# A change to a kernel

A Trainium2 kernel in raw Bass. Each change is traced through the code before it is run; then its result is given, and at the end why.

## The inputs

From the reference program:

~~~python
D_MODEL = 1024
BATCH = 1
SEQ = 256
DEPTH = 2
GRID_W = 64
HEAD_DIM = 128
ATTN_WIDTH = D_MODEL
N_HEADS = ATTN_WIDTH // HEAD_DIM
N_KV_HEADS = 2
GROUP = N_HEADS // N_KV_HEADS
KV_WIDTH = N_KV_HEADS * HEAD_DIM
Q_BLOCK = 128
ROPE_THETA = 10000.0
ROPE_HALF = HEAD_DIM // 2
POOL_WINDOWS = (2, 4, 8, 16)
N_POOL_GROUPS = 4
POOL_WIDTH = D_MODEL // 2
POOL_GROUP_DIM = POOL_WIDTH // N_POOL_GROUPS
IN_COLS = ATTN_WIDTH + 2 * KV_WIDTH + POOL_WIDTH + 2 * D_MODEL
N_PEER_HEADS = 8
PEER_QUERY_DIM = 512
SUBKEY_DIM = PEER_QUERY_DIM // 2
N_KEYS = 128
N_EXPERTS = N_KEYS * N_KEYS
PEER_TOPK = 16
TOKEN_BLOCK = 128
N_ADA = 6
EPS = 1e-6
DEPTH_2 = 4
N_MIXERS = 3
HEAD_DIM_2 = 64
ROT_DIM = HEAD_DIM_2 // 4
ROPE_THETA_2 = 500000.0
NORM_EPS = 1e-6
D_FF = 4 * D_MODEL
DIFF_HEADS = D_MODEL // (2 * HEAD_DIM_2)
DIFF_QK_WIDTH = DIFF_HEADS * 2 * HEAD_DIM_2
DIFF_V_DIM = 2 * HEAD_DIM_2
DIFF_IN = 2 * DIFF_QK_WIDTH + DIFF_HEADS * DIFF_V_DIM
DENSE_Q_BLOCK = 128
MOBA_TOPK = 3
def setup_inputs(seed=0):
    out = dict(first_inputs(seed))
    for name, value in second_inputs(seed + 1).items():
        if name != "x":
            out[name + "_2"] = value
    return out
def setup_inputs(seed=0):
    import zlib
    import numpy as np
    out = dict(_drawn_inputs(seed))
    spreads = {}
    factors = {'q_norm_w': 8.0,
     'k_norm_w': 8.0,
     'pool_scale': 2.972,
     'mlp_norm_g_2': 3.204,
     'diff_lam_q2_2': 4.059,
     'diff_subln_g_2': 3.852,
     'swa_b_in_2': 25.668,
     'swa_sinks_2': 18.377,
     'final_norm_g_2': 7.86}
    for name, (base, spread) in spreads.items():
        noise = np.random.default_rng([zlib.crc32(name.encode()), seed]).standard_normal(out[name].shape)
        drawn = base * np.exp(spread * noise) if base else spread * noise
        out[name] = __import__('jax').numpy.asarray(drawn.astype(out[name].dtype))
    for name, factor in factors.items():
        out[name] = (out[name] * factor).astype(out[name].dtype)
    return out
~~~

## The kernel

This version passes the check below. Parts that the changes do not touch are left out, as marked.

~~~python
from contextlib import ExitStack
import concourse.bass as bass
import numpy as np
from concourse import mybir
F32 = mybir.dt.float32
I32 = mybir.dt.int32
U32 = mybir.dt.uint32
ALU = mybir.AluOpType
ACT = mybir.ActivationFunctionType
AX = mybir.AxisListType.X
P = 128
D = 1024
S = 256
NT = S // P
KC = D // P
UC = 512
RING = 4
DEPTH = 2
EPS = 1e-6
N_ADA = 6
HD1 = 128
NQ1, NKV1 = 8, 2
NPG = 4
PH = 8
NKEY = 128
NEXP = NKEY * NKEY
TOPK = 16
GB = 8
DB = 4
V0 = GB + 2 * NT * TOPK
LANDED = 16 * PH * NT * TOPK // GB
DEPTH2 = 4
HD2 = 64
ROT = 16
D_FF = 4096
SWA_IN = 1280
NSWA = 4
POOL_WINDOWS = (2, 4, 8, 16)
CONSTS = [("ident", 128), ("cos", 128), ("sin", 128), ("zero", 512), ("causal", 512),
          ("band", 512), ("pool", 2048), ("inv", 8), ("iota", 16)]
COFF = {}
CW = 0
# ... lines 43 to 47 left out
    def put(name, a):
        lo, hi = COFF[name]
        t[:, lo:hi] = a.reshape(P, hi - lo)
# ... lines 51 to 64 left out
        lo = np.clip(tok - w // 2, 0, S)
# ... lines 66 to 72 left out
class Mixer:
    def __init__(self, nsub, join, width, vcol, kshare, vshare, nblk, scale, mask):
        self.nsub, self.join, self.width, self.vcol = nsub, join, width, vcol
        self.kshare, self.vshare, self.nblk, self.scale, self.mask = kshare, vshare, nblk, scale, mask
        self.nout = nsub // join
    def score_operands(self, s):
        if self.nsub == 8:
            return s, 8 + s // self.kshare, 0, 128
        c = s % 2
        return s // 2, 8 + s // self.kshare, 64 * c, 64 * c + 64
    def v_at(self, o):
        c = self.vcol + self.width * (o // self.vshare)
        return c, c + self.width
GQA = Mixer(8, 1, 128, 1280, 4, 4, 10, 128.0 ** -0.5, "zero")
DIFF = Mixer(16, 2, 128, 2048, 2, 1, 16, 0.125, "causal")
MOBA = Mixer(16, 1, 64, 2048, 2, 1, 16, 0.125, "causal")
SWA = Mixer(16, 1, 64, 1152, 8, 8, 10, 0.125, "band")
MIXERS2 = [DIFF, MOBA, SWA, DIFF]
LAM_INIT = [0.8 - 0.6 * float(np.exp(-0.3 * i)) for i in range(DEPTH2)]
class Counts:
    def __init__(self):
        self.unit = 0
        self.lin = 0
        self.tr = 0
        self.norm = 0
        self.xn = 0
        self.x = 0
        self.sc = 0
        self.out = 0
        self.slot = [0] * RING
    def next_slot(self):
        s = self.unit % RING
        self.unit += 1
        self.slot[s] += 1
        return s, 16 * self.slot[s]
# ... lines 108 to 114 left out
def program(nc, T, out):
    with ExitStack() as ctx:
        def sb(name, shape, dt=F32):
            return ctx.enter_context(nc.sbuf_tensor(name, shape, dt))
        def sem(name):
            return ctx.enter_context(nc.semaphore(name))
        ctx.enter_context(nc.allow_non_contiguous_dma(reason="small parameter vectors"))
        const = sb("const", [P, CW])
        def cst(name):
            lo, hi = COFF[name]
            return const[:, lo:hi]
        ident = cst("ident")
# ... lines 127 to 130 left out
        proj = sb("proj", [P, NT, 4096])
        ring = sb("ring", [P, RING, KC, UC])
        vbuf = sb("vbuf", [P, GB, D])
        rowb = sb("rowb", [P, 2, D])
        prow = sb("prow", [P, P])
        pcol = sb("pcol", [P, P])
        modc = sb("modc", [P, 48])
        cact = sb("cact", [P, KC])
        aff = sb("aff", [P, 4, KC])
        wrow = sb("wrow", [P, 4, P])
        st = sb("st", [P, 64])
# ... lines 142 to 165 left out
        lin = ctx.enter_context(nc.psum_tensor("lin", [P, 4, 512], F32))
        psT = ctx.enter_context(nc.psum_tensor("psT", [P, 2, 512], F32))
        psS = ctx.enter_context(nc.psum_tensor("psS", [P, 2, 512], F32))
# ... lines 169 to 176 left out
        skn = ring[:, 2, 0:2, :].rearrange("p j (q d) -> p j q d", q=2)
        diag = ring[:, 3, 0, :].rearrange("p (b n) -> p b n", b=DB)
        mixw = vbuf[:, 7, 512:1024].rearrange("p (g n) -> p g n", g=NPG)
        gdiag = vbuf[:, 7, 128:384].rearrange("p (g n) -> p g n", g=2)
        sc2 = xn[:, :, :].rearrange("p t (b n) -> p (t b) n", n=256)
        bias_row = vbuf[:, 0:2, :].rearrange("p a d -> p (a d)")
        aT = proj[:, 0, :].rearrange("p (b f s) -> p b f s", b=4, s=S)
        s_const = sem("const_loaded")
        s_par = sem("params_loaded")
        s_poolw = sem("pool_weights_loaded")
        ld = [sem(f"ring_slot_loaded{i}") for i in range(RING)]
# ... lines 188 to 195 left out
        lin_used = sem("linear_copied")
        p_tr = sem("params_transposed")
        p_col = sem("params_in_columns")
        s_cact = sem("c_activated")
        s_ada = sem("ada_done")
        s_mod = sem("mod_ready")
        s_gd = sem("gate_diag_ready")
        s_gb = sem("gate_rows_done")
        s_gbc = sem("gate_rows_copied")
        qk_ready = sem("qk_ready")
        hn_sq = sem("head_norm_mean_ready")
        hn_rs = sem("head_norm_rstd_ready")
        sc_done = sem("scores_done")
        sc_used = sem("scores_copied")
        sm_max = sem("score_max_ready")
# ... lines 211 to 253 left out
        waits_met = sem("waits_met")
        cleared = [ld, sk_ld, [s_par, s_poolw, x_ready, n_sq, n_rec, n_rstd,
                   xn_ready, tr_done, tr_used, lin_done, lin_used, p_tr, p_col, s_cact, s_ada,
                   s_mod, s_gd, s_gb, s_gbc, qk_ready, hn_sq, hn_rs, sc_done, sc_used, sm_max,
                   ex_done, pn_done, pt_copied, pt_done, pv_done, pv_used, pl_mm, pl_cp, tok_ready,
                   merged_ready, xf_ready, sk_done, sk_used, q_done, q_used, ps_done, ps_used,
                   idx_ready, u_free, v_free, h_ready, gate_ready, gelu_ready, w_ready,
                   dg_done, y_open, up_done, rl_done, a_done, a_free, dchain, achain]]
        def wait_loop(eng, s, value, alone=False):
            eng.wait_ge(s, value)
            if alone and not isinstance(value, int):
                eng.sem_inc(waits_met, 1)
        def layer_end(eng, l):
            eng.sem_inc(arrive, 1)
            wait_loop(eng, go, l + 1)
        block = ctx.enter_context(nc.Block())
        @block.sync
        def _(sp):
            sp.dma_start(const[:, :], T["consts"]).then_inc(s_const, 16)
            sp.dma_start(x[:, :, :], T["x"][0].rearrange("(t p) d -> p t d", p=P)).then_inc(s_const, 16)
            used = []
            def unit(C, src, used_up, kc=KC, cols=UC):
                n = C.unit
                slot, _ = C.next_slot()
                if n >= RING:
                    sp.wait_ge(*used[n - RING])
                used.append(used_up)
                dst = ring[:, slot, :, :].rearrange("p k n -> p (k n)")[:, 0:kc * cols]
                sp.dma_start(dst.rearrange("p (k n) -> p k n", k=kc), src).then_inc(ld[slot], 16)
            def cols_of(w, lo, n):
                return w.rearrange("(k p) n -> p k n", p=P)[:, :, lo:lo + n]
            with sp.Fori(0, DEPTH) as l:
                C = Counts()
                used.clear()
                sp.dma_start(prow[0:48, :], T["ada_b"][l].rearrange("(r j) -> r j", j=P)).then_inc(s_par, 16)
                sp.dma_start(prow[48:56, :], T["norm_mix_w"][l].rearrange("(r j) -> r j", j=P)).then_inc(s_par, 16)
                sp.dma_start(prow[56:64, :], T["norm_ffn_w"][l].rearrange("(r j) -> r j", j=P)).then_inc(s_par, 16)
                sp.dma_start(prow[64:72, :], T["c"].rearrange("a (r j) -> (a r) j", j=P)).then_inc(s_par, 16)
                sp.dma_start(prow[72:76, :], T["pool_scale"][l].rearrange("(r j) -> r j", j=P)).then_inc(s_par, 16)
                sp.dma_start(wrow[:, 0, :], T["q_norm_w"][l].rearrange("(a d) -> a d", a=1).to_broadcast([P, HD1])).then_inc(s_par, 16)
                sp.dma_start(wrow[:, 1, :], T["k_norm_w"][l].rearrange("(a d) -> a d", a=1).to_broadcast([P, HD1])).then_inc(s_par, 16)
                sp.dma_start(mixw[:, :, :], T["pool_mix_w"][l].rearrange("g c d -> c g d")).then_inc(s_par, 16)
                for n in range(N_ADA * D // UC):
                    unit(C, cols_of(T["ada_w"][l], n * UC, UC), (s_ada, n + 1))
                sp.dma_start(poolw, T["w_pool_o"][l].rearrange("(k p) n -> p k n", p=P)).then_inc(s_poolw, 16)
                for n in range(8):
                    unit(C, cols_of(T["w_in"][l], n * UC, UC), (lin_done, n + 1))
# ... lines 301 to 304 left out
                def head_loads(h, j, first):
                    if first:
                        sp.wait_ge(lin_done, 14)
                    else:
                        wait_loop(sp, q_done, h - 1)
                    sp.dma_start(ring[:, j, :, :], cols_of(T["w_query"][l], h * UC, UC)
                                 if isinstance(h, int) else
                                 T["w_query"][l].rearrange("(k p) (h n) -> h p k n", p=P, n=UC)[h]).then_inc(ld[j], 16)
                    if not first:
                        wait_loop(sp, sk_done, h - 1)
                    sp.dma_start(skn[:, j, :, :], T["sub_keys"][l].rearrange("h q n d -> h n q d")[h]).then_inc(sk_ld[j], 16)
# ... lines 316 to 320 left out
                sp.wait_ge(x_ready, 2)
                wait_loop(sp, arrive, 4 * l + 4, alone=True)
                for group in cleared:
                    for s in group:
                        sp.sem_clear(s)
                sp.sem_inc(go, 1)
            C = Counts()
            used.clear()
            sp.dma_start(rowb[:, 0, :], T["final_norm_w"].rearrange("(a d) -> a d", a=1).to_broadcast([P, D])).then_inc(s_par, 16)
            sp.dma_start(rowb[:, 1, :], T["final_norm_g_2"].rearrange("(a d) -> a d", a=1).to_broadcast([P, D])).then_inc(s_par, 16)
            sp.dma_start(prow[0:32, :], T["attn_norm_g_2"].rearrange("l (r j) -> (l r) j", j=P)).then_inc(s_par, 16)
            sp.dma_start(prow[32:64, :], T["mlp_norm_g_2"].rearrange("l (r j) -> (l r) j", j=P)).then_inc(s_par, 16)
            sp.dma_start(posi[:, :], T["positions_2"].rearrange("a (t p) -> p (a t)", p=P)).then_inc(s_par, 16)
            sp.dma_start(wrow[:, 0:2, :], T["diff_subln_g_2"].rearrange("(a l) d -> a l d", a=1).to_broadcast([P, 2, P])).then_inc(s_par, 16)
            sp.dma_start(sinks[:, :], T["swa_sinks_2"].to_broadcast([P, 16])).then_inc(s_par, 16)
            sp.dma_start(bias_row[:, 0:SWA_IN], T["swa_b_in_2"].to_broadcast([P, SWA_IN])).then_inc(s_par, 16)
            for i, m in enumerate(MIXERS2):
                slot = i // 3
                if m is DIFF:
                    if slot:
                        sp.wait_ge(lam_x, 1)
                    for v, name in enumerate(("q1", "k1", "q2", "k2")):
                        sp.dma_start(lamv[:, v, :], T[f"diff_lam_{name}_2"][slot:slot + 1, :].to_broadcast([P, HD2])).then_inc(lam_e, 16)
                w_in, w_o, n_in, cols = {0: (T["diff_w_in_2"], T["diff_w_out_2"], 6, UC),
                                         1: (T["moba_w_in_2"], T["moba_w_out_2"], 6, UC),
# ... lines 346 to 356 left out
                def up_load(n):
                    unit(C, up[n], (up_done, ub + n + 1))
                def down_load(n):
                    unit(C, down[n], (a_free, ub + n + 3), kc=4, cols=D)
# ... lines 361 to 382 left out
        def _(pe):
            def tr_group(C, srcs):
                if C.tr >= 2:
                    pe.wait_ge(tr_used, C.tr - 1)
                for n, src in enumerate(srcs):
                    mm = pe.transpose(psT[:, C.tr % 2, n * P:(n + 1) * P], src, ident)
                mm.then_inc(tr_done, 1)
                C.tr += 1
            def tr_all(C, buf):
                for k in range(0, KC, 2):
                    tr_group(C, [buf[:, t, (k + b) * P:(k + b + 1) * P] for b in range(2) for t in range(NT)])
            def norm(C):
                C.norm += 1
                C.xn += 2
                pe.wait_ge(xn_ready, C.xn)
                tr_all(C, xn)
            def linear(C, lhs, kc, rhs, cols):
                pair = 2 * (C.lin % 2)
                if C.lin >= 2:
                    pe.wait_ge(lin_used, C.lin - 1)
                for t in range(NT):
                    for k in range(kc):
                        mm = pe.matmul(lin[:, pair + t, 0:cols], lhs[:, k, t * P:(t + 1) * P], rhs[:, k, :],
                                       start=(k == 0), stop=(k == kc - 1))
                C.lin += 1
                return mm.then_inc(lin_done, 1)
            def linear_units(C, lhs, n, cols=UC):
                for _ in range(n):
                    slot, landed = C.next_slot()
                    pe.wait_ge(ld[slot], landed)
                    w = ring[:, slot, :, :].rearrange("p k n -> p (k n)")[:, 0:KC * cols].rearrange("p (k n) -> p k n", k=KC)
                    linear(C, lhs, KC, w, cols)
            def attention(C, m):
                pe.wait_ge(lin_used, C.lin)
                tr0 = C.tr
                if C.tr:
                    pe.wait_ge(tr_used, C.tr)
                for b in range(0, m.nblk, 2):
                    srcs = []
                    for blk in (b, b + 1):
                        for t in range(NT):
                            if m is SWA and blk >= 8:
                                srcs.append(xn[:, t, (blk - 8) * P:(blk - 7) * P])
                            else:
                                srcs.append(proj[:, t, blk * P:(blk + 1) * P])
                    tr_group(C, srcs)
                pe.wait_ge(tr_used, C.tr)
                for i in range(m.nsub + 2 * m.join):
                    if i < m.nsub:
                        g = C.sc + i
                        qb, kb, lo, hi = m.score_operands(i)
                        if g >= 2:
                            pe.wait_ge(sc_used, g - 1)
                        for t in range(NT):
                            mm = pe.matmul(psS[:, g % 2, t * S:(t + 1) * S], qkT[lo:hi, qb, t * P:(t + 1) * P],
                                           qkT[lo:hi, kb, :], start=True, stop=True)
                        mm.then_inc(sc_done, 1)
                    if i % m.join == 0 and 0 <= i // m.join - 1 < m.nout:
                        o = i // m.join - 1
                        g = C.out + o
                        pe.wait_ge(pn_done, g + 1)
                        if g >= 2:
                            pe.wait_ge(pt_copied, g - 1)
                        for kt in range(NT):
                            for t in range(NT):
                                mm = pe.transpose(psT[:, g % 2, kt * S + t * P:kt * S + (t + 1) * P],
                                                  pr[:, g % 2, t, kt * P:(kt + 1) * P], ident)
                        mm.then_inc(pt_done, 1)
                    if i % m.join == 0 and 0 <= i // m.join - 2:
                        values(C, m, i // m.join - 2)
                C.sc += m.nsub
                C.out += m.nout
            def values(C, m, o):
                g = C.out + o
                pe.wait_ge(pt_copied, g + 1)
                if g >= 2:
                    pe.wait_ge(pv_used, g - 1)
                a, b = m.v_at(o)
                for t in range(NT):
                    for kt in range(NT):
                        mm = pe.matmul(lin[:, g % 2, t * m.width:(t + 1) * m.width],
                                       pT[:, g % 2, kt, t * P:(t + 1) * P], proj[:, kt, a:b],
                                       start=(kt == 0), stop=(kt == NT - 1))
                mm.then_inc(pv_done, 1)
            pe.wait_ge(s_const, 32)
            with pe.Fori(0, DEPTH) as l:
                C = Counts()
                pe.wait_ge(s_par, 128)
                pe.transpose(psT[:, 0, 0:76], prow[0:76, :], ident[0:76, 0:76]).then_inc(p_tr, 1)
                pe.wait_ge(s_cact, 1)
                for n in range(N_ADA * D // UC):
                    slot, landed = C.next_slot()
                    pe.wait_ge(ld[slot], landed)
                    for j in range(4):
                        col = 4 * n + j
                        for k in range(KC):
                            mm = pe.matmul(psS[:, 0, col:col + 1], ring[:, slot, k, j * P:(j + 1) * P], cact[:, k:k + 1],
                                           start=(k == 0), stop=(k == KC - 1))
                    mm.then_inc(s_ada, 1)
                for n in range(2 * KC):
                    pe.wait_ge(s_gd, n + 1)
                    b = n // 4 % 4
                    pe.matmul(lin[:, n // 4, (n % 4) * P:(n % 4 + 1) * P], vbuf[:, 7, 0:P], gdiag[:, n % 2, :],
                              start=True, stop=True).then_inc(s_gb, 1)
                pe.wait_ge(s_gbc, 1)
                C.tr = 0
                norm(C)
                pe.wait_ge(tr_used, C.tr)
                for n in range(8):
                    slot, landed = C.next_slot()
                    pe.wait_ge(ld[slot], landed)
                    linear(C, xT, KC, ring[:, slot, :, :], UC)
                pe.wait_ge(qk_ready, 1)
                attention(C, GQA)
                pe.wait_ge(pt_copied, C.out)
# ... lines 498 to 513 left out
                for n in range(2):
                    slot, landed = C.next_slot()
                    pe.wait_ge(ld[slot], landed)
                    linear(C, xT, KC, ring[:, slot, :, :], UC)
                pe.wait_ge(pl_cp, 2)
# ... lines 519 to 524 left out
                for n in range(2):
                    slot, landed = C.next_slot()
                    pe.wait_ge(ld[slot], landed)
                    linear(C, xT, KC, ring[:, slot, :, :], UC)
                norm(C)
# ... lines 530 to 565 left out
                def expert_sum(h, j, t):
                    for k in range(TOPK):
                        n = 16 * (NT * j + t) + k
                        wait_loop(pe, dg_done, (h - j) * 32 + n + 1)
                        wait_loop(pe, v_ld[n % GB], l * LANDED + (h - j) * 64 + 16 * (n // GB + 1))
                        for half in range(2):
                            mm = pe.matmul(lin[:, 2 * half + t, :], diag[:, n % DB, :],
                                           vbuf[:, n % GB, half * 512:(half + 1) * 512], start=False, stop=False,
                                           skip_group_check=True)
                        mm.then_inc(v_free, 1)
# ... lines 576 to 592 left out
            C = Counts()
# ... lines 594 to 622 left out
                def bank(n):
                    return (psT, psS)[n % 2]
                def up(n, b, slot, landed):
                    wait_loop(pe, ld[slot], landed)
                    if not (isinstance(n, int) and n + ub < 2):
                        wait_loop(pe, rl_done, n + ub - 1)
                    for f in range(4):
                        for k in range(KC):
                            mm = pe.matmul(bank(b)[:, f // 2, (f % 2) * S:(f % 2 + 1) * S],
                                           ring[:, slot, k, f * P:(f + 1) * P], xT[:, k, :],
                                           start=(k == 0), stop=(k == KC - 1))
                    mm.then_inc(up_done, 1)
# ... lines 635 to 662 left out
        def _(act):
            chain = [0]
            def link(ins):
                chain[0] += 1
                ins.then_inc(achain, 1)
                act.wait_ge(achain, chain[0])
            def norm(C):
                if C.x:
                    act.wait_ge(x_ready, C.x)
                n = C.norm
                for t in range(NT):
                    if t:
                        act.wait_ge(n_sq, 2 * n + 1)
                    elif n:
                        act.wait_ge(n_rstd, n)
                    act.activation(tokb[:, 0, :], x[:, t, :], ACT.Square, accum_out=st[:, t:t + 1]).then_inc(n_sq, 1)
                act.wait_ge(n_rec, n + 1)
                act.activation(st[:, 4:6], st[:, 2:4], ACT.Sqrt).then_inc(n_rstd, 1)
                C.norm += 1
                C.xn += 2
            def attention(C, m):
                for i in range(m.nsub + m.join):
                    if i < m.nsub:
                        g = C.sc + i
                        act.wait_ge(sm_max, g + 1)
                        o = C.out + i // m.join
                        if m.join == 1:
                            if o >= 2:
                                act.wait_ge(pt_done, o - 1)
                        else:
                            if i >= 2:
                                act.wait_ge(pn_done, o)
                            if o >= 2 and i % 2 == 0:
                                act.wait_ge(pt_done, o - 1)
                        dst = pr if m.join == 1 else None
                        for t in range(NT):
                            if m.join == 1:
                                to = pr[:, g % 2, t, :]
                            else:
                                to = rope_t[:, 2 * (g % 2) + t, 0:S]
                            a = act.activation(to, sm[:, g % 2, t, :], ACT.Exp, bias=st[:, 12 + 2 * (g % 2) + t:13 + 2 * (g % 2) + t],
                                               accum_out=st[:, 16 + 2 * (g % 2) + t:17 + 2 * (g % 2) + t])
                        if m is SWA:
                            a = act.activation(st[:, 20 + 2 * (g % 2):22 + 2 * (g % 2)], st[:, 12 + 2 * (g % 2):14 + 2 * (g % 2)],
                                               ACT.Exp, bias=sinks[:, i:i + 1])
                        a.then_inc(ex_done, 1)
                    if i % m.join == 0 and i // m.join >= 1:
                        g = C.out + i // m.join - 1
                        act.wait_ge(pt_done, g + 1)
                        if g >= 2:
                            act.wait_ge(pv_done, g - 1)
                        act.activation(pT[:, g % 2, :, :].rearrange("p a s -> p (a s)"), psT[:, g % 2, :], ACT.Copy).then_inc(pt_copied, 1)
                C.sc += m.nsub
                C.out += m.nout
            act.wait_ge(s_const, 32)
            with act.Fori(0, DEPTH) as l:
                C = Counts()
                chain[0] = 0
                act.wait_ge(p_col, 1)
                act.activation(cact[:, :], pcol[:, 64:72], ACT.Silu).then_inc(s_cact, 1)
                act.wait_ge(s_gb, 2 * KC)
                act.activation(rowb[:, :, :].rearrange("p a d -> p (a d)"), lin[:, :, :].rearrange("p b n -> p (b n)"), ACT.Copy).then_inc(s_gbc, 1)
                norm(C)
                for n in range(8):
                    act.wait_ge(lin_done, C.lin + 1)
                    pair = 2 * (C.lin % 2)
                    a = act.activation(proj[:, :, n * UC:(n + 1) * UC], lin[:, pair:pair + 2, :],
                                       ACT.Copy if n < 4 else ACT.Sigmoid)
                    a.then_inc(lin_used, 1)
                    C.lin += 1
                act.wait_ge(hn_sq, 1)
                act.activation(st[:, 44:64], st[:, 24:44], ACT.Sqrt).then_inc(hn_rs, 1)
                attention(C, GQA)
                act.wait_ge(pl_mm, 1)
                act.wait_ge(pv_done, C.out)
                act.activation(mT.rearrange("p a s -> p (a s)"), psS[:, :, :].rearrange("p b n -> p (b n)"), ACT.Copy).then_inc(pl_cp, 1)
                act.wait_ge(pl_mm, 2)
                act.wait_ge(pt_done, C.out)
# ... lines 741 to 746 left out
                def query_copies(h):
                    if not (isinstance(h, int) and h == 0):
                        wait_loop(act, ps_done, h)
                    wait_loop(act, sk_done, h + 1)
                    act.activation(skT.rearrange("p a k -> p (a k)"), psS[:, 0, :], ACT.Copy).then_inc(sk_used, 1)
                    wait_loop(act, q_done, h + 1)
                    act.activation(qTx.rearrange("p a s -> p (a s)"), psT[:, :, :].rearrange("p b n -> p (b n)"), ACT.Copy).then_inc(q_used, 1)
                def expert_weights(h, j, t):
                    cb = NT * j + t
# ... lines 756 to 762 left out
                    for k in range(TOPK):
                        n = 16 * cb + k
                        wait_loop(act, v_free, (h - j) * 32 + (n + 1 - DB + V0))
                        act.activation(diag[:, n % DB, :], ident, ACT.Copy, scale=actw[:, cb, k:k + 1]).then_inc(dg_done, 1)
                query_copies(0)
                with act.Fori(0, PH // 2 - 1) as hp:
# ... lines 769 to 779 left out
            C = Counts()
# ... lines 781 to 805 left out
                def relu(n, b):
                    wait_loop(act, up_done, n + ub + 1)
                    wait_loop(act, a_done, n + ub - 1) if not (isinstance(n, int) and n + ub < 2) else None
                    src = (psT, psS)[b]
                    act.activation(rl(b), src[:, :, :].rearrange("p b n -> p (b n)"), ACT.Relu).then_inc(rl_done, 1)
                def rl(b):
                    return proj[:, 1, b * 1024:(b + 1) * 1024]
# ... lines 813 to 821 left out
        def _(dve):
            chain = [0]
            def link(ins):
                chain[0] += 1
                ins.then_inc(dchain, 1)
                dve.wait_ge(dchain, chain[0])
            def restart_chain():
                dve.sem_clear(dchain)
                chain[0] = 0
            def norm(C, gain_row=None):
                n = C.norm
                dve.wait_ge(n_sq, 2 * n + 2)
                link(dve.tensor_scalar(st[:, 2:4], st[:, 0:2], 1.0 / D, EPS, ALU.mult, ALU.add))
                link(dve.reciprocal(st[:, 2:4], st[:, 2:4]))
                dve.sem_inc(n_rec, 1)
                dve.wait_ge(n_rstd, n + 1)
                for t in range(NT):
                    if gain_row is None:
                        dve.tensor_scalar(xn[:, t, :], x[:, t, :], st[:, 4 + t:5 + t], None, ALU.mult).then_inc(xn_ready, 1)
                    else:
                        to = gain_row[1]
                        link(dve.scalar_tensor_tensor(out=to[:, t, :], in0=x[:, t, :], scalar=st[:, 4 + t:5 + t], in1=gain_row[0],
                                                      op0=ALU.mult, op1=ALU.mult))
                C.norm += 1
                C.xn += 2
            def tr_copy(C, dst, scale=None, shift=None):
                dve.wait_ge(tr_done, C.tr + 1)
                for b in range(2):
                    src = psT[:, C.tr % 2, b * S:(b + 1) * S]
                    if scale is None:
                        ins = dve.tensor_copy(dst(b), src)
                    elif shift is None:
                        ins = dve.tensor_scalar(dst(b), src, scale(b), None, ALU.mult)
                    else:
                        ins = dve.tensor_scalar(dst(b), src, scale(b), shift(b), ALU.mult, ALU.add)
                ins.then_inc(tr_used, 1)
                C.tr += 1
            def tr_all(C, scale=None, shift=None):
                for k in range(0, KC, 2):
                    tr_copy(C, lambda b: xT[:, k + b, :],
                            None if scale is None else (lambda b: scale[:, k + b:k + b + 1]),
                            None if shift is None else (lambda b: shift[:, k + b:k + b + 1]))
            def residual(C, gates):
                for n in range(2):
                    dve.wait_ge(lin_done, C.lin + 1)
                    pair = 2 * (C.lin % 2)
                    for t in range(NT):
# ... lines 869 to 873 left out
                        else:
                            ins = dve.tensor_tensor(xs, xs, lin[:, pair + t, :], ALU.add)
                    ins.then_inc(lin_used, 1)
                    C.lin += 1
                dve.wait_ge(lin_used, C.lin)
                dve.sem_inc(x_ready, 1)
                C.x += 1
            def attention(C, m):
                dve.wait_ge(qk_ready, 1)
                for b in range(0, m.nblk, 2):
                    if b < 8:
                        tr_copy(C, lambda c: qkT[:, b + c, :], lambda c: m.scale)
                    else:
                        tr_copy(C, lambda c: qkT[:, b + c, :])
                for i in range(m.nsub + 3 * m.join):
                    if i < m.nsub:
                        g = C.sc + i
                        dve.wait_ge(sc_done, g + 1)
                        if g >= 2:
                            dve.wait_ge(ex_done, g - 1)
                        for t in range(NT):
                            mask = cst(m.mask)[:, t * S:(t + 1) * S]
                            ins = dve.tensor_tensor_reduce(sm[:, g % 2, t, :], psS[:, g % 2, t * S:(t + 1) * S], mask, 1.0, -3e38,
                                                           ALU.add, ALU.max, st[:, 10 + t:11 + t])
                        ins.then_inc(sc_used, 1)
                        dve.wait_ge(sc_used, g + 1)
                        nm = st[:, 12 + 2 * (g % 2):14 + 2 * (g % 2)]
                        if m is SWA:
                            ins = dve.tensor_scalar(nm, st[:, 10:12], sinks[:, i:i + 1], -1.0, ALU.max, ALU.mult)
                        else:
                            ins = dve.tensor_scalar(nm, st[:, 10:12], -1.0, None, ALU.mult)
                        ins.then_inc(sm_max, 1)
                        dve.wait_ge(sm_max, g + 1)
                    if 0 <= i - 1 < m.nsub:
                        probs(C, m, i - 1)
                    if i % m.join == 0 and 0 <= i // m.join - 3 < m.nout:
                        heads(C, m, i // m.join - 3)
                C.sc += m.nsub
                C.out += m.nout
            def heads(C, m, o):
                g = C.out + o
                dve.wait_ge(pv_done, g + 1)
                dve.tensor_copy(tokb[:, :, o * m.width:(o + 1) * m.width],
                                lin[:, g % 2, 0:NT * m.width].rearrange("p (t w) -> p t w", t=NT)).then_inc(pv_used, 1)
            def probs(C, m, s):
                g = C.sc + s
                o = C.out + s // m.join
                dve.wait_ge(ex_done, g + 1)
                r = st[:, 16 + 2 * (g % 2):18 + 2 * (g % 2)]
                if m is SWA:
                    link(dve.tensor_tensor(r, r, st[:, 20 + 2 * (g % 2):22 + 2 * (g % 2)], ALU.add))
                link(dve.reciprocal(r, r))
                if m is DIFF and s % 2 == 1:
                    link(dve.tensor_scalar(r, r, st[:, 60:61], None, ALU.mult))
                for t in range(NT):
                    rt = st[:, 16 + 2 * (g % 2) + t:17 + 2 * (g % 2) + t]
                    if m is not DIFF:
                        ins = dve.tensor_scalar(pr[:, g % 2, t, :], pr[:, g % 2, t, :], rt, None, ALU.mult)
                    elif s % 2 == 0:
                        if t == 0 and o >= 2:
                            dve.wait_ge(pt_done, o - 1)
                        ins = dve.tensor_scalar(pr[:, o % 2, t, :], rope_t[:, 2 * (g % 2) + t, 0:S], rt, None, ALU.mult)
                    else:
                        ins = dve.scalar_tensor_tensor(out=pr[:, o % 2, t, :], in0=rope_t[:, 2 * (g % 2) + t, 0:S], scalar=rt,
                                                       in1=pr[:, o % 2, t, :], op0=ALU.mult, op1=ALU.add)
                if s % m.join == m.join - 1:
                    ins.then_inc(pn_done, 1)
                    dve.wait_ge(pn_done, o + 1)
                else:
                    link(ins)
            def head_rms(src, heads, lo, ready):
                for t in range(NT):
                    for name, (a, n) in enumerate(heads):
                        sq = xn[:, t, 0:n * P]
                        link(dve.tensor_tensor(sq, src[:, t, a:a + n * P], src[:, t, a:a + n * P], ALU.mult))
                        link(dve.tensor_reduce(st[:, lo:lo + n], sq.rearrange("p (h d) -> p h d", d=P), AX, ALU.add))
                        lo += n
                r = st[:, 24:lo]
                link(dve.tensor_scalar(r, r, 1.0 / P, EPS, ALU.mult, ALU.add))
                link(dve.reciprocal(r, r))
                dve.sem_inc(hn_sq, 1)
                dve.wait_ge(hn_rs, ready)
            dve.wait_ge(s_const, 32)
            dve.memset(base_f[:, :], 0.0).then_inc(pchain, 1)
            dve.wait_ge(pchain, 1)
            with dve.Fori(0, DEPTH) as l:
                C = Counts()
                chain[0] = 0
                dve.wait_ge(p_tr, 1)
                link(dve.memset(vbuf[:, 7, 0:P], 1.0))
                dve.tensor_copy(pcol[:, 0:76], psT[:, 0, 0:76]).then_inc(p_col, 1)
                dve.wait_ge(p_col, 1)
                dve.wait_ge(s_ada, 12)
                link(dve.tensor_tensor(modc[:, :], psS[:, 0, 0:48], pcol[:, 0:48], ALU.add))
                for a, w, scl in ((0, 48, 8), (1, 56, 32)):
                    link(dve.tensor_scalar(aff[:, a, :], modc[:, scl:scl + 8], 1.0, None, ALU.add))
                    link(dve.tensor_tensor(aff[:, a, :], aff[:, a, :], pcol[:, w:w + 8], ALU.mult))
                for n in range(2 * KC):
                    if n >= 2:
                        dve.wait_ge(s_gb, n - 1)
                    col = (16 if n < KC else 40) + n % KC
                    dve.tensor_scalar(gdiag[:, n % 2, :], ident, modc[:, col:col + 1], None, ALU.mult).then_inc(s_gd, 1)
                norm(C)
                tr_all(C, aff[:, 0, :], modc[:, 0:8])
                C.lin += 8
                dve.wait_ge(lin_used, C.lin)
                head_rms(proj, ((0, NQ1), (D, NKV1)), 24, 1)
                for t in range(NT):
                    for h in range(NQ1 + NKV1):
# ... lines 983 to 1000 left out
                        dve.tensor_tensor(x1, tt[0], tt[1], ALU.subtract)
                        link(dve.tensor_tensor(x2, tt[2], tt[3], ALU.add))
                dve.sem_inc(qk_ready, 1)
                attention(C, GQA)
                dve.wait_ge(pv_used, C.out)
                dve.sem_inc(tok_ready, 1)
                tr_all(C)
# ... lines 1008 to 1027 left out
                def top16(src, work, n, v, iu):
                    link(dve.max(v[:, 0:8], src))
                    link(dve.max_index(iu[:, 0:8], v[:, 0:8], src))
                    link(dve.match_replace(work, v[:, 0:8], src, -3e38))
                    link(dve.max(v[:, 8:16], work))
                    link(dve.max_index(iu[:, 8:16], v[:, 8:16], work))
# ... lines 1034 to 1044 left out
                    def down(a):
                        return a.rearrange("p (a b) -> p a b", b=1).to_broadcast(grid)
                    def along(a):
                        return a.rearrange("p (a b) -> p a b", a=1).to_broadcast(grid)
                    def m(q):
                        return sc2[:, q, :].rearrange("p (a b) -> p a b", a=TOPK)
# ... lines 1051 to 1097 left out
            C = Counts()
# ... lines 1099 to 1106 left out
            TWO_PI = 2.0 * np.pi
            PARTS = [6.28125, float(np.float32(TWO_PI - 6.28125).view(np.uint32) & np.uint32(0xFFFFF000)) * 0]
# ... lines 1109 to 1111 left out
            ROUND = 12582912.0
# ... lines 1113 to 1129 left out
            for i, m in enumerate(MIXERS2):
# ... lines 1131 to 1152 left out
                        C.lin += 1
                    nh = 18
                else:
                    C.lin += 6
                    dve.wait_ge(lin_used, C.lin)
                    nh = 32
                for t in range(NT):
                    v = proj[:, t, 0:nh * HD2].rearrange("p (h d) -> p h d", d=HD2)
# ... lines 1161 to 1195 left out
                def square(n, b, ab):
                    wait_loop(dve, rl_done, n + ub + 1)
                    wait_loop(dve, a_free, n + ub + 1)
                    src = proj[:, 1, b * 1024:(b + 1) * 1024]
                    dve.tensor_tensor(aT[:, b, :, :].rearrange("p f s -> p (f s)"), src, src, ALU.mult).then_inc(a_done, 1)
# ... lines 1201 to 1238 left out
def kernel(**inputs):
# ... lines 1240 to 1243 left out
    for name in INS1 + INS2:
        a = np.ascontiguousarray(inputs[name])
        arrays[f"in_{name}"] = a
        tensors[name] = nc.dram_tensor(f"in_{name}", a.shape, mybir.dt.from_np(a.dtype), kind="ExternalInput").ap()
    arrays["in_consts"] = const_table()
    tensors["consts"] = nc.dram_tensor("in_consts", (P, CW), F32, kind="ExternalInput").ap()
    out = nc.dram_tensor("out_0", (1, S, D), F32, kind="ExternalOutput").ap()
# ... lines 1251 to 1254 left out
~~~

## The check

Each version is built for the chip and then run in the instruction-level simulator with its race detector on. The run must end, and the outputs must be finite and agree with the reference within bounds. A version can fail by a data race, a semaphore race, a deadlock, NaN or inf, wrong values, a read of memory that it has not written, or a refusal by the build. The simulator fills memory that was never written with NaN and refuses most reads of bytes that still belong to an earlier tile. The race detector takes semaphore waits and drains, with what follows from them, as order. Queue order serves between TensorE's matmuls and transposes, except in the row-tile case below; on another engine it does not order a compute instruction's write after an earlier compute instruction's read, whatever the distance. It also counts as data races, when nothing orders them, two engines on one PSUM bank and 32-partition quadrant, reads included; two matmuls from different row tiles of one tiling mode into one bank and quadrant; and two Pool instructions in which different Q7 cores both read or both write the same 16 partitions, the cores being counted from each operand's start partition. A wait on an engine's compute instruction covers its earlier compute instructions. Most reads of SBUF or PSUM bytes last written under another tensor's name are refused, padding included.

## Change 1, to the kernel above

~~~diff
--- before.py
+++ after.py
@@ -80,6 +80,9 @@
             return s, 8 + s // self.kshare, 0, 128
         c = s % 2
         return s // 2, 8 + s // self.kshare, 64 * c, 64 * c + 64
+    def head_at(self, i, lag):
+        d = i - self.join - lag
+        return d // self.join if d >= 0 and d % self.join == 0 and d // self.join < self.nout else None
     def v_at(self, o):
         c = self.vcol + self.width * (o // self.vshare)
         return c, c + self.width
@@ -177,7 +180,8 @@
         skn = ring[:, 2, 0:2, :].rearrange("p j (q d) -> p j q d", q=2)
         diag = ring[:, 3, 0, :].rearrange("p (b n) -> p b n", b=DB)
         mixw = vbuf[:, 7, 512:1024].rearrange("p (g n) -> p g n", g=NPG)
-        gdiag = vbuf[:, 7, 128:384].rearrange("p (g n) -> p g n", g=2)
+        ones = vbuf[:, 7, 0:P]
+        ada_acc = proj[:, 0, 0:2 * UC].rearrange("p (a n) -> p a n", a=2)
         sc2 = xn[:, :, :].rearrange("p t (b n) -> p (t b) n", n=256)
         bias_row = vbuf[:, 0:2, :].rearrange("p a d -> p (a d)")
         aT = proj[:, 0, :].rearrange("p (b f s) -> p b f s", b=4, s=S)
@@ -199,8 +203,7 @@
         s_cact = sem("c_activated")
         s_ada = sem("ada_done")
         s_mod = sem("mod_ready")
-        s_gd = sem("gate_diag_ready")
-        s_gb = sem("gate_rows_done")
+        acc_ready = sem("ada_partial_sums_ready")
         s_gbc = sem("gate_rows_copied")
         qk_ready = sem("qk_ready")
         hn_sq = sem("head_norm_mean_ready")
@@ -254,7 +257,7 @@
         waits_met = sem("waits_met")
         cleared = [ld, sk_ld, [s_par, s_poolw, x_ready, n_sq, n_rec, n_rstd,
                    xn_ready, tr_done, tr_used, lin_done, lin_used, p_tr, p_col, s_cact, s_ada,
-                   s_mod, s_gd, s_gb, s_gbc, qk_ready, hn_sq, hn_rs, sc_done, sc_used, sm_max,
+                   s_mod, acc_ready, s_gbc, qk_ready, hn_sq, hn_rs, sc_done, sc_used, sm_max,
                    ex_done, pn_done, pt_copied, pt_done, pv_done, pv_used, pl_mm, pl_cp, tok_ready,
                    merged_ready, xf_ready, sk_done, sk_used, q_done, q_used, ps_done, ps_used,
                    idx_ready, u_free, v_free, h_ready, gate_ready, gelu_ready, w_ready,
@@ -293,8 +296,11 @@
                 sp.dma_start(wrow[:, 0, :], T["q_norm_w"][l].rearrange("(a d) -> a d", a=1).to_broadcast([P, HD1])).then_inc(s_par, 16)
                 sp.dma_start(wrow[:, 1, :], T["k_norm_w"][l].rearrange("(a d) -> a d", a=1).to_broadcast([P, HD1])).then_inc(s_par, 16)
                 sp.dma_start(mixw[:, :, :], T["pool_mix_w"][l].rearrange("g c d -> c g d")).then_inc(s_par, 16)
+                for g in range(2):
+                    lo = (3 * g + 2) * D
+                    sp.dma_start(rowb[:, g, :], T["ada_b"][l][lo:lo + D].rearrange("(a d) -> a d", a=1).to_broadcast([P, D])).then_inc(s_par, 16)
                 for n in range(N_ADA * D // UC):
-                    unit(C, cols_of(T["ada_w"][l], n * UC, UC), (s_ada, n + 1))
+                    unit(C, cols_of(T["ada_w"][l], n * UC, UC), (acc_ready, n + 1))
                 sp.dma_start(poolw, T["w_pool_o"][l].rearrange("(k p) n -> p k n", p=P)).then_inc(s_poolw, 16)
                 for n in range(8):
                     unit(C, cols_of(T["w_in"][l], n * UC, UC), (lin_done, n + 1))
@@ -427,7 +433,7 @@
                                 srcs.append(proj[:, t, blk * P:(blk + 1) * P])
                     tr_group(C, srcs)
                 pe.wait_ge(tr_used, C.tr)
-                for i in range(m.nsub + 2 * m.join):
+                for i in range(m.nsub + 3):
                     if i < m.nsub:
                         g = C.sc + i
                         qb, kb, lo, hi = m.score_operands(i)
@@ -437,8 +443,8 @@
                             mm = pe.matmul(psS[:, g % 2, t * S:(t + 1) * S], qkT[lo:hi, qb, t * P:(t + 1) * P],
                                            qkT[lo:hi, kb, :], start=True, stop=True)
                         mm.then_inc(sc_done, 1)
-                    if i % m.join == 0 and 0 <= i // m.join - 1 < m.nout:
-                        o = i // m.join - 1
+                    o = m.head_at(i, 1)
+                    if o is not None:
                         g = C.out + o
                         pe.wait_ge(pn_done, g + 1)
                         if g >= 2:
@@ -448,8 +454,9 @@
                                 mm = pe.transpose(psT[:, g % 2, kt * S + t * P:kt * S + (t + 1) * P],
                                                   pr[:, g % 2, t, kt * P:(kt + 1) * P], ident)
                         mm.then_inc(pt_done, 1)
-                    if i % m.join == 0 and 0 <= i // m.join - 2:
-                        values(C, m, i // m.join - 2)
+                    o = m.head_at(i, 2)
+                    if o is not None:
+                        values(C, m, o)
                 C.sc += m.nsub
                 C.out += m.nout
             def values(C, m, o):
@@ -467,23 +474,19 @@
             pe.wait_ge(s_const, 32)
             with pe.Fori(0, DEPTH) as l:
                 C = Counts()
-                pe.wait_ge(s_par, 128)
+                pe.wait_ge(s_par, 160)
                 pe.transpose(psT[:, 0, 0:76], prow[0:76, :], ident[0:76, 0:76]).then_inc(p_tr, 1)
-                pe.wait_ge(s_cact, 1)
                 for n in range(N_ADA * D // UC):
-                    slot, landed = C.next_slot()
-                    pe.wait_ge(ld[slot], landed)
-                    for j in range(4):
-                        col = 4 * n + j
-                        for k in range(KC):
-                            mm = pe.matmul(psS[:, 0, col:col + 1], ring[:, slot, k, j * P:(j + 1) * P], cact[:, k:k + 1],
-                                           start=(k == 0), stop=(k == KC - 1))
+                    C.next_slot()
+                    pe.wait_ge(acc_ready, n + 1)
+                    acc = ada_acc[:, n % 2, :]
+                    if n // 2 % 3 == 2:
+                        mm = pe.matmul(lin[:, 2 * (n // 6) + n % 2, :], ones, acc, start=True, stop=True)
+                    else:
+                        for j in range(4):
+                            mm = pe.matmul(psS[:, 0, 4 * n + j:4 * n + j + 1], acc[:, j * P:(j + 1) * P], ones[:, 0:1],
+                                           start=True, stop=True)
                     mm.then_inc(s_ada, 1)
-                for n in range(2 * KC):
-                    pe.wait_ge(s_gd, n + 1)
-                    b = n // 4 % 4
-                    pe.matmul(lin[:, n // 4, (n % 4) * P:(n % 4 + 1) * P], vbuf[:, 7, 0:P], gdiag[:, n % 2, :],
-                              start=True, stop=True).then_inc(s_gb, 1)
                 pe.wait_ge(s_gbc, 1)
                 C.tr = 0
                 norm(C)
@@ -681,7 +684,7 @@
                 C.norm += 1
                 C.xn += 2
             def attention(C, m):
-                for i in range(m.nsub + m.join):
+                for i in range(m.nsub + 2):
                     if i < m.nsub:
                         g = C.sc + i
                         act.wait_ge(sm_max, g + 1)
@@ -706,8 +709,8 @@
                             a = act.activation(st[:, 20 + 2 * (g % 2):22 + 2 * (g % 2)], st[:, 12 + 2 * (g % 2):14 + 2 * (g % 2)],
                                                ACT.Exp, bias=sinks[:, i:i + 1])
                         a.then_inc(ex_done, 1)
-                    if i % m.join == 0 and i // m.join >= 1:
-                        g = C.out + i // m.join - 1
+                    if m.head_at(i, 1) is not None:
+                        g = C.out + m.head_at(i, 1)
                         act.wait_ge(pt_done, g + 1)
                         if g >= 2:
                             act.wait_ge(pv_done, g - 1)
@@ -720,8 +723,6 @@
                 chain[0] = 0
                 act.wait_ge(p_col, 1)
                 act.activation(cact[:, :], pcol[:, 64:72], ACT.Silu).then_inc(s_cact, 1)
-                act.wait_ge(s_gb, 2 * KC)
-                act.activation(rowb[:, :, :].rearrange("p a d -> p (a d)"), lin[:, :, :].rearrange("p b n -> p (b n)"), ACT.Copy).then_inc(s_gbc, 1)
                 norm(C)
                 for n in range(8):
                     act.wait_ge(lin_done, C.lin + 1)
@@ -730,8 +731,9 @@
                                        ACT.Copy if n < 4 else ACT.Sigmoid)
                     a.then_inc(lin_used, 1)
                     C.lin += 1
-                act.wait_ge(hn_sq, 1)
-                act.activation(st[:, 44:64], st[:, 24:44], ACT.Sqrt).then_inc(hn_rs, 1)
+                    if n == 2:
+                        act.wait_ge(hn_sq, 1)
+                        act.activation(st[:, 44:64], st[:, 24:44], ACT.Sqrt).then_inc(hn_rs, 1)
                 attention(C, GQA)
                 act.wait_ge(pl_mm, 1)
                 act.wait_ge(pv_done, C.out)
@@ -885,7 +887,7 @@
                         tr_copy(C, lambda c: qkT[:, b + c, :], lambda c: m.scale)
                     else:
                         tr_copy(C, lambda c: qkT[:, b + c, :])
-                for i in range(m.nsub + 3 * m.join):
+                for i in range(m.nsub + 4):
                     if i < m.nsub:
                         g = C.sc + i
                         dve.wait_ge(sc_done, g + 1)
@@ -906,8 +908,8 @@
                         dve.wait_ge(sm_max, g + 1)
                     if 0 <= i - 1 < m.nsub:
                         probs(C, m, i - 1)
-                    if i % m.join == 0 and 0 <= i // m.join - 3 < m.nout:
-                        heads(C, m, i // m.join - 3)
+                    if m.head_at(i, 3) is not None:
+                        heads(C, m, m.head_at(i, 3))
                 C.sc += m.nsub
                 C.out += m.nout
             def heads(C, m, o):
@@ -960,23 +962,37 @@
                 C = Counts()
                 chain[0] = 0
                 dve.wait_ge(p_tr, 1)
-                link(dve.memset(vbuf[:, 7, 0:P], 1.0))
+                link(dve.memset(ones, 1.0))
                 dve.tensor_copy(pcol[:, 0:76], psT[:, 0, 0:76]).then_inc(p_col, 1)
                 dve.wait_ge(p_col, 1)
+                dve.wait_ge(s_cact, 1)
+                slots = Counts()
+                for n in range(N_ADA * D // UC):
+                    slot, landed = slots.next_slot()
+                    dve.wait_ge(ld[slot], landed)
+                    if n >= 2:
+                        dve.wait_ge(s_ada, n - 1)
+                    acc = ada_acc[:, n % 2, :]
+                    link(dve.tensor_scalar(acc, ring[:, slot, 0, :], cact[:, 0:1], None, ALU.mult))
+                    for k in range(1, KC):
+                        ins = dve.scalar_tensor_tensor(out=acc, in0=ring[:, slot, k, :], scalar=cact[:, k:k + 1], in1=acc,
+                                                       op0=ALU.mult, op1=ALU.add)
+                        if k < KC - 1:
+                            link(ins)
+                    ins.then_inc(acc_ready, 1)
                 dve.wait_ge(s_ada, 12)
-                link(dve.tensor_tensor(modc[:, :], psS[:, 0, 0:48], pcol[:, 0:48], ALU.add))
+                dve.wait_ge(s_par, 16 * 10)
+                dve.tensor_tensor(rowb[:, :, :].rearrange("p a d -> p (a d)"), rowb[:, :, :].rearrange("p a d -> p (a d)"),
+                                  lin[:, :, :].rearrange("p b n -> p (b n)"), ALU.add).then_inc(s_gbc, 1)
+                dve.wait_ge(s_gbc, 1)
+                for lo in (0, 24):
+                    link(dve.tensor_tensor(modc[:, lo:lo + 16], psS[:, 0, lo:lo + 16], pcol[:, lo:lo + 16], ALU.add))
                 for a, w, scl in ((0, 48, 8), (1, 56, 32)):
                     link(dve.tensor_scalar(aff[:, a, :], modc[:, scl:scl + 8], 1.0, None, ALU.add))
                     link(dve.tensor_tensor(aff[:, a, :], aff[:, a, :], pcol[:, w:w + 8], ALU.mult))
-                for n in range(2 * KC):
-                    if n >= 2:
-                        dve.wait_ge(s_gb, n - 1)
-                    col = (16 if n < KC else 40) + n % KC
-                    dve.tensor_scalar(gdiag[:, n % 2, :], ident, modc[:, col:col + 1], None, ALU.mult).then_inc(s_gd, 1)
                 norm(C)
                 tr_all(C, aff[:, 0, :], modc[:, 0:8])
-                C.lin += 8
-                dve.wait_ge(lin_used, C.lin)
+                dve.wait_ge(lin_used, 3)
                 head_rms(proj, ((0, NQ1), (D, NKV1)), 24, 1)
                 for t in range(NT):
                     for h in range(NQ1 + NKV1):
@@ -1001,6 +1017,8 @@
                         dve.tensor_tensor(x1, tt[0], tt[1], ALU.subtract)
                         link(dve.tensor_tensor(x2, tt[2], tt[3], ALU.add))
                 dve.sem_inc(qk_ready, 1)
+                C.lin += 8
+                dve.wait_ge(lin_used, C.lin)
                 attention(C, GQA)
                 dve.wait_ge(pv_used, C.out)
                 dve.sem_inc(tok_ready, 1)
@@ -1153,8 +1171,8 @@
                         C.lin += 1
                     nh = 18
                 else:
+                    dve.wait_ge(lin_used, C.lin + 4)
                     C.lin += 6
-                    dve.wait_ge(lin_used, C.lin)
                     nh = 32
                 for t in range(NT):
                     v = proj[:, t, 0:nh * HD2].rearrange("p (h d) -> p h d", d=HD2)
~~~

### Trace

**Step 1. The hunks in order.**
- `head_at(i, lag)`: new index rule for the attention pipeline.
- `gdiag` goes. `ones` names `vbuf[:, 7, 0:P]`, and `ada_acc` is two 512-column buffers in `proj[:, 0, 0:1024]`.
- `s_gd` and `s_gb` go; `acc_ready` comes and is in `cleared`.
- SP: two `rowb` bias loads on `s_par`; ada ring slots are now released by `acc_ready`.
- PE attention: bound `nsub + 3`, transposes at lag 1, values at lag 2.
- PE ada: `s_par` 160, ones-matmuls into `lin` and `psS`; the gate loop goes.
- ACT attention: bound `nsub + 2`, copy at lag 1. The `rowb` copy goes; the head Sqrt moves to `n == 2`.
- DVE attention: bound `nsub + 4`, heads at lag 3.
- DVE ada: reads the ring, builds partial sums, adds `lin` to `rowb`, fills part of `modc`. `head_rms` waits for `lin_used` 3, the wait for 8 moves later, and the DIFF/MOBA wait becomes `C.lin + 4`.

**Step 2. Parameter counts.** Per layer SP issues five `prow`, two `wrow`, one `mixw` and two `rowb` loads: 10 × 16 = 160. PE and DVE both wait for 160, the full count, so no partial completion can satisfy them. `s_par` is cleared at the layer end, so the second phase counts from zero.

**Step 3. Does the layer 1 `rowb` load overwrite rows still being read?** The residual ends with `dve.wait_ge(lin_used, C.lin)` and then `sem_inc(x_ready, 1)`. SP waits for `x_ready` 2 and all four arrivals before looping. The loads come after.

**Step 4. Ring slots.** DVE waits `ld[slot]` for 16 × landing. For n=0..3 that is 16, for n=4..7 it is 32, for n=8..11 it is 48. SP reloads for unit 4 after `acc_ready` 1, which sits on the last DVE read of slot 0 (k=7); the earlier k are linked. Unit 12 waits for `acc_ready` 9, which releases slot 0. PE calls `C.next_slot()` twelve times without waiting, so its first `w_in` wait is slot 0 at 64, the fourth landing. Counts agree.

**Step 5. Partial-sum buffers.** For n=0, k=0 writes `acc` 0, k=1..6 are linked, k=7 raises `acc_ready`. For n=2 DVE waits for `s_ada` 1, PE's finish with buffer 0. For n=11 it waits for 10, releasing buffer 1. Each k reads the previous k's result only after a `dchain` wait. `cact` is read after `s_cact` 1, and `ones` is memset under a link before `acc_ready`. Dropping PE's `s_cact` wait loses nothing, since PE no longer reads `cact`.

Could ACT overwrite `proj[:, 0, 0:512]` early? Its first copy needs `lin_done` 1, which PE raises after all ada matmuls and after `s_gbc`. That orders it.

**Step 6. Values and columns.** `acc[p, c]` is the sum over k of `ring[p, k, c] * cact[p, k]`. With `ones` stationary the matmul sums over p and repeats the result on every partition. `n // 2 % 3 == 2` picks n=4,5,10,11, into `lin` banks 0,1,2,3. These are columns 2048:3072 and 5120:6144, matching `lo = (3 * g + 2) * D` = 2048 and 5120. The others fill `psS` columns 0..15 and 24..39, exactly those read into `modc`.

`modc` 16:24 and 40:48 are no longer written; the printed readers use 0:8, 8:16 and 32:40, and the old gate reader is deleted. The gate lines of `residual` are left out, so nothing more is claimed there.

Repeated `start=True` in one `psS` bank: the Trainium skill's PSUM page says the flag clears written bits, not data. Each column is a one-matmul group, so nothing accumulates across that.

**Step 7. The `rowb` add.** One SBUF input, one PSUM input and an SBUF output, all fp32: legal, because the same page allows one PSUM tensor input on VectorE. It comes after `s_ada` 12, so all `lin` writes are finished. PE overwrites `lin` only after `s_gbc` 1, which the add raises. ACT no longer touches `lin` there.

**Step 8. ACT runs ahead.** Its norm now starts right after Silu, writing `tokb[:, 0, :]` and `st` 0:2. In layer 0 `x` is covered by `s_const` 32; in layer 1 by `go`. DVE's ada work uses `proj`, `ring`, `cact` and `rowb`. Their named bytes are separate, though the declaration of `tokb` is left out.

**Step 9. Can the Sqrt at `n == 2` block?** ACT's third copy raises `lin_used` to 3, then ACT waits for `hn_sq`. DVE finishes `tr_all` from PE's completed transposes, sees 3 and runs `head_rms` over columns 0:1280, all in units 0..2. It raises `hn_sq` without needing unit 3. PE may stop at unit 5, which waits for `lin_used` 4; ACT supplies it after the Sqrt. DVE's wait for 8 follows `qk_ready` and depends on ACT, PE and SP's ring loads. No cycle.

Does early head work touch live bytes? The scratch `xn` was read by PE transposes, ordered by `tr_done`. ACT's later copies begin at column 1536. The rope scratch lines are left out; an alias there with `xT`, which PE still reads, is neither shown nor assumed.

**Step 10. DIFF/MOBA wait.** Four units give 2048 columns and `nh * HD2` is 2048. V units 4 and 5 are PE's concern: `attention` has `pe.wait_ge(lin_used, C.lin)`. DVE's own later `lin_used` increments follow `lin_done` from PE, hence follow ACT's six; no mixed count arises.

**Step 11. Attention, join 1 (8 or 16 scores).** Transpose o is at i=o+2, values at o+3, heads at o+4.

First trips: PE i=0,1 are scores; at i=2 transpose 0 needs `pn_done` 1, done by DVE at i=1.

Middle, i=5: ACT exp 5 needs `pt_done` 4, PE's transpose 3 at i=5, which needs probs 3, DVE i=4, needing exp 3. PE values 2 needs `pt_copied` 3, ACT i=4, and `pv_used` 1, heads 0 at DVE i=4. All dependencies go backwards.

Last, nsub 8: copy 7 at ACT i=9 <10; values 7 at PE i=10 <11; heads 7 at DVE i=11 <12.

**Step 12. Attention, join 2.** Transpose at i=2o+3, values 2o+4, heads 2o+5. Middle, o=2: transpose at i=7 needs probs 5, DVE i=6. ACT copy is at i=7 after exp 7, which needs `pn_done` 3 (probs 5 again). Values at i=8 needs that copy and heads 0 from DVE i=5. Heads 2 at DVE i=9 needs PE i=8. ACT exp 8 needs `pt_done` 3 (PE i=7) and `pn_done` 4 (probs 7, DVE i=8, needing exp 7 and, earlier in that trip, PE's score 8). Last, o=7: 17 <18, 18 <19, 19 <20.

**Step 13. Buffer reuse under the new lags.** A `psT` bank is rewritten after `pt_copied` g-1, `pT` after `pv_done` g-1, a `lin` bank after `pv_used` g-1, `pr` after `pt_done` o-1. The counts follow the head, not the trip, so the new lags leave them exact. `st` 16:20 is rewritten by exp i after `sm_max` i+1, which DVE raises after finishing probs i-2.

**Step 14. Weighing.** No fault was found. The riskiest new access is the partial sum in `proj[:, 0, 0:1024]`, closed by `dve.wait_ge(s_ada, n - 1)` on reuse and by ACT's `lin_done` wait on overwrite. The residual doubt is an alias in the unseen rope scratch, now overlapping the tail of the projection. The forecast is that the version passes.

Verdict before the run: it passes the check (chance of passing: 84 in 100).

### Result

The version passed the check.

## Why change 1 passed

A near version read memory that it had not written, or went out of bounds:

~~~text
RuntimeError: Attempt to read data for psum tensor psS (id: 3) accessed memory that's partially uninitialized
~~~

From that version to this one:

~~~diff
--- before.py
+++ after.py
@@ -986,5 +986,6 @@
                                   lin[:, :, :].rearrange("p b n -> p (b n)"), ALU.add).then_inc(s_gbc, 1)
                 dve.wait_ge(s_gbc, 1)
-                link(dve.tensor_tensor(modc[:, :], psS[:, 0, 0:48], pcol[:, 0:48], ALU.add))
+                for lo in (0, 24):
+                    link(dve.tensor_tensor(modc[:, lo:lo + 16], psS[:, 0, lo:lo + 16], pcol[:, lo:lo + 16], ALU.add))
                 for a, w, scl in ((0, 48, 8), (1, 56, 32)):
                     link(dve.tensor_scalar(aff[:, a, :], modc[:, scl:scl + 8], 1.0, None, ALU.add))
~~~

The place most easily broken is the set of `psS` columns that are still written. PE now sends n=4, 5, 10 and 11 to `lin` through `if n // 2 % 3 == 2`. Only the other eight units reach `psS[:, 0, 4 * n + j:4 * n + j + 1]`: n=0..3 give columns 0 to 15, n=6..9 give 24 to 39. Columns 16 to 23 and 40 to 47 get nothing.

The passing version reads just the written ranges: `for lo in (0, 24):` with `psS[:, 0, lo:lo + 16]`. The near version kept `psS[:, 0, 0:48]`, so it read sixteen columns that no matmul writes in the first layer before that read. Its message names `psS` as "partially uninitialized", which fits this one differing read. The rule comes from the check, which refuses reads of memory never written.

The printed later readers of `modc` take 0:8, 8:16 and 32:40, all written. The gate columns are now covered by the `rowb` add, which takes all four `lin` banks after `s_ada` 12. In the old kernel the wide read was safe because every n wrote four `psS` columns.

On a chip. No chip run of this version is shown, and a pass in the simulator leaves that open.

The trace in hindsight. The forecast was right. Step 6 decided it: written columns 0..15 and 24..39 are "exactly those read into `modc`", which recounts correctly. Step 14 ranked the `proj` partial sums as riskiest, whereas the near run broke at the `psS` read. Step 13's claim that `sm_max` i+1 is raised "after finishing probs i-2" holds: DVE raises it at trip i, after trip i-1, which ran probs i-2. The pass settles the open alias doubts of steps 8 and 9 for the simulator; both touched left-out lines, as did the `residual` remark in step 6.

To carry over. When a change sends some loop trips to another PSUM tensor, list the columns the remaining trips write and compare them with every read of the old tensor, wide slices included.
